# A change to a kernel

A Trainium2 kernel in Tile for eight cores. Each change is traced through the code before it is run; then its result is given, and at the end why.

## The inputs

From the reference program:

~~~python
D_MODEL = 1024
BATCH = 1
SEQ = 1024
DEPTH = 1
D_MIX = D_MODEL
M_HEADS = 4
M_DH = 96
M_W = M_HEADS * M_DH
M_CHUNK = 64
M_CONV = 4
A_HEADS = 6
A_KV = 2
A_DH = 64
A_W = A_HEADS * A_DH
A_KVW = A_KV * A_DH
WINDOW = 128
S_HEADS = 4
S_DH = 64
S_W = S_HEADS * S_DH
S_BLOCK = 128
EPS = 1e-6
SPLITS = (M_W, M_W, M_HEADS, M_HEADS, M_W,
          A_W, A_KVW, A_KVW, A_W,
          S_W, S_W, S_W, S_W)
N_IN = int(sum(SPLITS))
OFFSETS = tuple(int(o) for o in np.cumsum(SPLITS)[:-1])
kernel_name = "hymba_style_mlstm_swa_stickbreak"
_drawn_inputs = setup_float32
def setup_float32(seed: int = 0) -> dict:
    key = jax.random.key(0)
    ks = jax.random.split(key, 20)
    nrm = jax.random.normal
    f32 = jnp.float32
    d = D_MODEL
    return {
        "x": nrm(ks[0], (BATCH, SEQ, d), f32),
        "c": nrm(ks[1], (BATCH, d), f32),
        "w_mod": nrm(ks[2], (DEPTH, d, 3 * d), f32) * (0.5 * d ** -0.5),
        "b_mod": nrm(ks[3], (DEPTH, 3 * d), f32) * 0.02,
        "g_pre": 1.0 + 0.05 * nrm(ks[4], (DEPTH, d), f32),
        "g_post": 1.0 + 0.05 * nrm(ks[5], (DEPTH, d), f32),
        "w_in": nrm(ks[6], (DEPTH, d, N_IN), f32) * d ** -0.5,
        "m_conv_w": nrm(ks[7], (DEPTH, M_CONV, M_W), f32) * M_CONV ** -0.5,
        "m_conv_b": nrm(ks[8], (DEPTH, M_W), f32) * 0.02,
        "m_wq": nrm(ks[9], (DEPTH, M_HEADS, M_DH, M_DH), f32) * M_DH ** -0.5,
        "m_wk": nrm(ks[10], (DEPTH, M_HEADS, M_DH, M_DH), f32) * M_DH ** -0.5,
        "m_b_i": nrm(ks[11], (DEPTH, M_HEADS), f32) * 0.1,
        "m_b_f": 3.0 + 0.5 * nrm(ks[12], (DEPTH, M_HEADS), f32),
        "m_norm_g": 1.0 + 0.05 * nrm(ks[13], (DEPTH, M_W), f32),
        "m_skip": 1.0 + 0.05 * nrm(ks[14], (DEPTH, M_W), f32),
        "a_sinks": nrm(ks[15], (DEPTH, A_HEADS), f32) * 0.5,
        "w_out": nrm(ks[16], (DEPTH, D_MIX, d), f32) * D_MIX ** -0.5,
    }
def setup_float32(seed=0):
    import zlib
    import numpy as np
    out = dict(_drawn_inputs(seed))
    spreads = {}
    factors = {'g_post': 3.543,
     'm_conv_b': 7.75,
     'm_b_i': 200.0,
     'm_norm_g': 5.603,
     'm_skip': 8.0,
     'a_sinks': 140.601}
    for name, (base, spread) in spreads.items():
        noise = np.random.default_rng([zlib.crc32(name.encode()), seed]).standard_normal(out[name].shape)
        drawn = base * np.exp(spread * noise) if base else spread * noise
        out[name] = __import__('jax').numpy.asarray(drawn.astype(out[name].dtype))
    for name, factor in factors.items():
        out[name] = (out[name] * factor).astype(out[name].dtype)
    return out
def setup_inputs():
    return {k: jnp.asarray(v).astype(jnp.bfloat16) for k, v in setup_float32(0).items()}
~~~

## The kernel

This version passes the check below.

~~~python
import numpy as np
import ml_dtypes
import concourse.bass as bass
from concourse import masks
from concourse import mybir
from concourse.libnrt import PhysicalAddress, logical_to_physical_core_id
from concourse.kernels.custom_comms.operand import get_peer_info
BF = mybir.dt.bfloat16
F32 = mybir.dt.float32
ALU = mybir.AluOpType
ACTF = mybir.ActivationFunctionType
AX = mybir.AxisListType
CORES = ("core_a", "core_b", "hbm")
GROUPS = [list(range(8))]
EPS = 1e-6
SLOPES = [2.0 ** (-8.0 * (n + 1) / 6.0) for n in range(6)]
O_MU, O_MV, O_MI, O_MZ = 0, 384, 768, 776
O_AQ, O_AK, O_AV, O_AZ = 1160, 1544, 1672, 1800
O_SQ, O_SK, O_SV, O_SZ = 2184, 2440, 2696, 2952
def input_shard_spec():
    return {
        "w_mod": (None, CORES, None),
        "c": (None, CORES),
    }
def _peer(arm, r):
    logical = arm.logical - arm.logical % 8 + r
    d = PhysicalAddress.from_phys(logical_to_physical_core_id(logical, arm.node_id_4), node_id=arm.node_id_4)
    mask = get_peer_info(arm.pa, d).peer_dma_mask
    return d, mask, bin(mask).count("1")
def _tables():
    p = np.arange(128)
    tok = 2 * (p % 64) + p // 64
    perm = np.zeros((128, 128), np.float32)
    perm[p, tok] = 1.0
    trin = -(tok[:, None] >= tok[None, :]).astype(np.float32)
    smask = np.zeros((2, 128, 4, 128), np.float32)
    mmask = np.zeros((2, 128, 2, 128), np.float32)
    for h in range(2):
        t = 2 * p + h
        for b in range(2):
            s = 128 * b + tok
            smask[h, :, 1 - b] = np.where(s[:, None] < t[None, :], 0.0, -30000.0)
            mmask[h, :, b] = np.where(s[:, None] <= t[None, :], 0.0, -1e30)
        smask[h, :, 2] = smask[h, :, 0]
    f8 = np.ones((8, 144), np.float32)
    f8[:, 0:8] = np.eye(8)
    f8[:, 8:16] = np.triu(np.ones((8, 8)), 1)
    s2 = np.concatenate([tok, tok + 128])
    rel = (128 + tok[:, None] - s2[None, :]).astype(np.float32)
    ok = (rel >= 0) & (rel < 128)
    relt = np.zeros((2, 128, 256), np.float32)
    relt[0] = np.where(ok & (s2[None, :] >= 128), rel, 1e30)
    relt[1] = np.where(ok, rel, 1e30)
    flg = np.zeros((2, 128, 1), np.float32)
    flg[1] = 1.0
    return dict(
        trin=trin.astype(ml_dtypes.bfloat16), perm=perm, f8=f8,
        smask=smask.reshape(2, 128, 512).astype(ml_dtypes.bfloat16),
        mmask=mmask.reshape(2, 128, 256).astype(ml_dtypes.bfloat16),
        relt=relt.astype(ml_dtypes.bfloat16), flg=flg,
    )
def kernel(tc, ins, outs):
    nc = tc.nc
    V, A, P, T, SP = nc.vector, nc.scalar, nc.gpsimd, nc.tensor, nc.sync
    out = outs[0]
    tabs = {k: nc.inline_tensor(v, name="tab_" + k) for k, v in _tables().items()}
    pid = nc.partition_id()
    h = nc.snap(pid % 2, min_val=0, max_val=1)
    prv = nc.snap((pid + 7) % 8, min_val=0, max_val=7)
    nz = nc.snap((pid + 7) // 8, min_val=0, max_val=1)
    with tc.sbuf_pool(name="sb", bufs=1) as sb, tc.psum_pool(name="ps", bufs=1) as pp:
        def tile(shape, dt, name, bufs=1, tag=None):
            return sb.tile(shape, dt, name=name, tag=tag or name, bufs=bufs)
        cnt = [0]
        def pst(shape, dt=F32, tag="mm", bufs=None):
            cnt[0] += 1
            return pp.tile(shape, dt, name=f"{tag}{cnt[0]}", tag=tag, bufs=bufs or {"mm": 2, "x": 5, "acc": 1}[tag])
        def after(b, a):
            b, a = getattr(b, "ins", b), getattr(a, "ins", a)
            tc.add_manual_dep(b, a.name, mybir.DependencyInfo(mybir.DependencyClass.NoSync, mybir.DependencyReason.DATA), reason="order")
            return b
        ms = tc.manual_schedule()
        ms.__enter__()
        zer = tile([128, 128], BF, "zer")
        zer5 = tile([128, 512], BF, "zer5")
        V.memset(zer5[:], 0.0)
        V.memset(zer[:], 0.0)
        xb2 = tile([128, 2, 1024], BF, "xb2")
        rowsA = tile([32, 128], BF, "rowsA")
        ident_ = tile([128, 128], BF, "ident_")
        ident = ident_[:]
        negones_ = tile([128, 128], BF, "negones_")
        negones = negones_[:]
        V.memset(negones, -1.0)
        rowsG = tile([8, 128], BF, "rowsG")
        r8 = lambda ap: ap.rearrange("o (j p) -> (o j) p", p=128)
        ccol = tile([128, 1], BF, "ccol")
        wm = tile([128, 3072], BF, "wm")
        wmv = ins["w_mod"][0]
        trin_ = tile([128, 128], BF, "trin_")
        trin = trin_[:]
        A.dma_start(out=ccol[:], in_=ins["c"].rearrange("o p -> p o"))
        A.dma_start(out=wm[:, 0:1024], in_=wmv[:, 0:1024])
        A.dma_start(out=wm[:, 1024:2048], in_=wmv[:, 1024:2048])
        A.preload_act_table_set("silu_and_others")
        P.dma_start(out=rowsA[8:32], in_=r8(ins["b_mod"]))
        P.dma_start(out=rowsA[0:8], in_=r8(ins["g_pre"]))
        masks.make_identity(nc, ident)
        rowsB = tile([28, 96], BF, "rowsB")
        P.dma_start(out=rowsB[0:16], in_=ins["m_conv_w"][0].rearrange("k (g c) -> (k g) c", c=96))
        P.dma_start(out=rowsB[16:20], in_=ins["m_conv_b"].rearrange("o (g c) -> (o g) c", c=96))
        P.dma_start(out=rowsB[20:24], in_=ins["m_norm_g"].rearrange("o (g c) -> (o g) c", c=96))
        P.dma_start(out=rowsB[24:28], in_=ins["m_skip"].rearrange("o (g c) -> (o g) c", c=96))
        P.dma_start(out=rowsG[:], in_=r8(ins["g_post"]))
        wi = ins["w_in"][0].rearrange("(k p) c -> p k c", p=128)
        bulk = []
        def bulk_dma(o, i, depth=680000):
            size = 2 if o.dtype == BF else 4
            for n_ in o.shape:
                size *= n_
            d = SP.dma_start(out=o, in_=i)
            ahead = 0
            for d0, s0 in reversed(bulk):
                if ahead >= depth:
                    tc.add_manual_dep(d.ins, d0.ins.name, mybir.DependencyInfo(mybir.DependencyClass.Sync, mybir.DependencyReason.DATA), reason="bulk depth")
                    break
                ahead += s0
            bulk.append((d, size))
        def xload(b, who):
            xv = ins["x"][0, bass.ds(who * 128, 128)].rearrange("(t h) d -> h t d", h=2)
            for hh in range(2):
                bulk_dma(xb2[64 * hh:64 * hh + 64, b], xv[hh])
        xload(1, pid)
        xload(0, prv)
        def wload(name, c0, n, parts=2):
            w = tile([128, 8, n], BF, name)
            st = 8 // parts
            for a in range(parts):
                bulk_dma(w[:, st * a:st * a + st], wi[:, st * a:st * a + st, c0:c0 + n])
            return w
        bif = tile([128, 2, 4], BF, "bif")
        wG = wload("wG", O_MI, 8, 1)
        wS = wload("wS", O_SQ, 512, 8)
        flg = tile([128, 1], F32, "flg")
        bulk_dma(flg[:], tabs["flg"][bass.ds(nz, 1)].rearrange("o p c -> (o p) c"))
        f8 = tile([8, 144], F32, "f8")
        bulk_dma(f8[:], tabs["f8"][:, :])
        ident8, stril8, ones8 = f8[:, 0:8], f8[:, 8:16], f8[:, 16:144]
        erow = f8[:, 16:144]
        perm = tile([128, 128], F32, "perm")
        bulk_dma(perm[:], tabs["perm"][:, :])
        wMu = wload("wMu", O_MU, 384, 4)
        wqk = tile([96, 2, 4, 96], BF, "wqk")
        bulk_dma(wqk[:, 0], ins["m_wq"][0].rearrange("g d e -> d g e"))
        bulk_dma(wqk[:, 1], ins["m_wk"][0].rearrange("g d e -> d g e"))
        wMv = wload("wMn", O_MV, 384, 4)
        relt = tile([128, 256], BF, "relt")
        bulk_dma(relt[:], tabs["relt"][bass.ds(nz, 1)].rearrange("o p c -> (o p) c"))
        snk = tile([128, 6], BF, "snk")
        bulk_dma(snk[:], ins["a_sinks"][0:1, :].partition_broadcast(128).rearrange("p o f -> p (o f)"))
        mmask = tile([128, 2, 128], BF, "mmask")
        bulk_dma(mmask[:], tabs["mmask"][bass.ds(h, 1)].rearrange("o p (b t) -> (o p) b t", b=2))
        wA = wload("wA", O_AQ, 640, 4)
        wSv = wload("wSv", O_SV, 256, 2)
        bulk_dma(wm[:, 2048:3072], wmv[:, 2048:3072])
        wZm = wload("wZm", O_MZ, 384, 4)
        wZs = wload("wZs", O_SZ, 256, 2)
        wZa = wload("wZa", O_AZ, 384, 4)
        smask = tile([128, 4, 128], BF, "smask")
        bulk_dma(smask[:], tabs["smask"][bass.ds(h, 1)].rearrange("o p (b t) -> (o p) b t", b=4))
        bulk_dma(trin, tabs["trin"][:, :])
        wo = ins["w_out"][0]
        wo_as = tile([128, 5, 1024], BF, "wo_as")
        wo_m = tile([96, 4, 1024], BF, "wo_m")
        wov = wo[384:1024].rearrange("(b p) d -> p b d", p=128)
        wov2 = wo[0:384].rearrange("(g p) d -> p g d", p=96)
        for b in range(5):
            bulk_dma(wo_as[:, b:b + 1], wov[:, b:b + 1], 200000)
        for gg in range(4):
            bulk_dma(wo_m[:, gg:gg + 1], wov2[:, gg:gg + 1], 200000)
        mhalf = tile([128, 4], F32, "mhalf")
        V.memset(mhalf[:], -0.5)
        gmod = tile([128, 8], F32, "gmod")
        epsc = tile([128, 1], F32, "epsc")
        V.memset(epsc[:], EPS)
        onesr = tile([128, 128], F32, "onesr")
        V.memset(onesr[:], 1.0)
        onesb = tile([128, 128], BF, "onesb")
        V.memset(onesb[:], 1.0)
        vMs = tile([128, 8, 97], BF, "vMs")
        V.memset(vMs[:, :, 96:97], 1.0)
        moda = tile([128, 8, 16], F32, "moda")
        gMs, gMr = [tile([128, 8, 2], F32, n) for n in ("gMs", "gMr")]
        qkMs, qkMr = [tile([96, 8, 192], BF, n) for n in ("qkMs", "qkMr")]
        vMr = tile([128, 8, 97], BF, "vMr")
        qkSs, qkSr = [tile([64, 8, 192], BF, n) for n in ("qkSs", "qkSr")]
        vSs, vSr = [tile([128, 8, 40], F32, n) for n in ("vSs", "vSr")]
        ymS, ymr = [tile([96, 8, 64], BF, n) for n in ("ymS", "ymr")]
        ysS, ysr = [tile([128, 8, 64], BF, n) for n in ("ysS", "ysr")]
        shared = [moda, gMr, qkMr, vMr, qkSr, vSr, ymr, ysr]
        cc_ctx = tc.collective(replica_groups=GROUPS, shared_outs=[s_[:] for s_ in shared], sems=8)
        cc = cc_ctx.__enter__()
        def coll(k, out_ap, in_ap, **pat):
            inc = cc.remote_dma_broadcast_einops(out_ap, in_ap, remote_sem=cc.sems[k], **pat)
            trig = cc.last_trigger
            cc.wait_inc(cc.sems[k], inc, acquire=[out_ap])
            return trig
        A2A = dict(rearrange="R p S f -> S p R f")
        S = {}
        def keep_warm(n, tag="acc"):
            if S.get("live") is not None:
                live = S["live"]
                for _ in range(n):
                    T.matmul(live, zer[:], zer5[:, 0:live.shape[1]], start=False, stop=False, skip_group_check=True)
                return
            warm = pst([128, 512], tag=tag)
            for _ in range(n):
                T.matmul(warm[:], zer[:], zer5[:], start=True, stop=True, skip_group_check=True)
        keep_warm(6)
        A.activation(ccol[:], ccol[:], ACTF.Silu)
        A.preload_act_table_set("natural_log_exp_and_others")
        tps = pst([128, 32], BF)
        T.transpose(tps[:], rowsA[:], ident[0:32, 0:32])
        colA = tile([128, 32], F32, "colA")
        V.tensor_copy(colA[:], tps[:])
        V.tensor_scalar(colA[:, 8:32], colA[:, 8:32], 0.125, None, ALU.mult)
        V.tensor_scalar(colA[:, 16:24], colA[:, 16:24], 0.125, None, ALU.add)
        mps = pst([128, 16])
        for j in range(16):
            T.matmul(mps[:, j:j + 1], wm[:, 128 * j:128 * (j + 1)], ccol[:], start=True, stop=True)
        junk = tile([128, 1024], BF, "junk")
        ssx = tile([128, 3], F32, "ssx")
        rx = tile([128, 2], F32, "rx")
        xn = tile([128, 2, 1024], BF, "xn")
        KD = 5
        xo = [pst([128, KD, 128], BF, tag="x"), pst([128, 8 - KD, 128], BF, tag="x")]
        tl = {1: [xo[k // KD][:, k % KD] for k in range(8)]}
        modm = tile([128, 16], F32, "modm")
        hT = tile([128, 8, 2, 128], BF, "hT")
        gs = tile([128, 8], F32, "gs")
        modf = tile([128, 16], F32, "modf")
        def norm1(b):
            if b == 0:
                A.activation(junk[:], xb2[:, b], ACTF.Square, accum_out=ssx[:, b:b + 1])
            else:
                A.activation(junk[:, 0:640], xb2[:, b, 0:640], ACTF.Square, accum_out=ssx[:, b:b + 1])
                V.scalar_tensor_tensor(junk[:, 640:1024], xb2[:, b, 640:1024], 1.0, xb2[:, b, 640:1024], ALU.mult, ALU.mult, accum_out=ssx[:, 2:3])
                V.tensor_tensor(ssx[:, b:b + 1], ssx[:, b:b + 1], ssx[:, 2:3], ALU.add)
            A.activation(rx[:, b:b + 1], ssx[:, b:b + 1], ACTF.Ln, bias=epsc[:], scale=1.0 / 1024)
            A.activation(rx[:, b:b + 1], rx[:, b:b + 1], ACTF.Exp, scale=-0.5)
        def norm2(b):
            V.tensor_scalar(xn[:, b], xb2[:, b], rx[:, b:b + 1], None, ALU.mult)
        def norm3(b, tiles):
            for k in range(8):
                T.transpose(tiles[k], xn[:, b, 128 * k:128 * (k + 1)], ident)
        def modulate(b, tiles, ks, act):
            for k in ks:
                if act:
                    A.activation(hT[:, k, b], tiles[k], ACTF.Identity, bias=modf[:, k:k + 1], scale=gs[:, k:k + 1])
                else:
                    V.tensor_scalar(hT[:, k, b], tiles[k], gs[:, k:k + 1], modf[:, k:k + 1], ALU.mult, ALU.add)
        V.tensor_tensor(modm[:], mps[:], colA[:, 8:24], ALU.add)
        norm1(1)
        tpb = pst([96, 28], BF)
        T.transpose(tpb[:], rowsB[:], ident[0:28, 0:28])
        tpg = pst([128, 8], BF)
        T.transpose(tpg[:], rowsG[:], ident[0:8, 0:8])
        keep_warm(2)
        cdiag = tile([96, 4, 4, 96], BF, "cdiag")
        def cdiags(gg):
            P.tensor_tensor(cdiag[:, gg], ident[0:96, 0:96].unsqueeze(1).to_broadcast([96, 4, 96]), cw[:, gg].unsqueeze(2).to_broadcast([96, 4, 96]), ALU.mult)
        coll(0, moda[:], modm[:], repeat="R p f -> S p R f")
        P.dma_start(out=bif[:, 0], in_=ins["m_b_i"][0:1, :].partition_broadcast(128).rearrange("p o f -> p (o f)"))
        P.dma_start(out=bif[:, 1], in_=ins["m_b_f"][0:1, :].partition_broadcast(128).rearrange("p o f -> p (o f)"))
        V.tensor_scalar(xn[:, 1], xb2[:, 1], rx[:, 1:2], None, ALU.mult)
        colB = tile([96, 28], F32, "colB")
        V.tensor_copy(colB[:], tpb[:])
        V.tensor_scalar(colB[:, 20:24], colB[:, 20:24], 0.5, None, ALU.mult)
        V.tensor_scalar(colB[:, 24:28], colB[:, 24:28], 0.25, None, ALU.mult)
        cw = colB[:, 0:16].rearrange("p (k g) -> p g k", k=4)
        colG = tile([128, 8], BF, "colG")
        V.tensor_copy(colG[:], tpg[:])
        norm3(1, tl[1])
        norm1(0)
        cdiags(0)
        keep_warm(5)
        V.tensor_reduce(modf[:], moda[:].rearrange("p r f -> p f r"), AX.X, ALU.add)
        V.tensor_tensor(gs[:], modf[:, 8:16], colA[:, 0:8], ALU.mult)
        modulate(1, tl[1], range(0, KD), False)
        modulate(1, tl[1], range(KD, 8), True)
        def proj(ps, lhs, rhs):
            for k in range(8):
                T.matmul(ps, lhs(k), rhs(k), start=(k == 0), stop=(k == 7))
        own = lambda k: hT[:, k, 1]
        both = lambda k: hT[:, k].rearrange("p b t -> p (b t)")
        gh = lambda ap: ap.rearrange("p (g h) f -> p g h f", h=2)
        hU = tile([128, 8, 2, 66], BF, "hU")
        def prev_t():
            xp = [pst([128, KD, 128], BF, tag="x"), pst([128, 8 - KD, 128], BF, tag="x")]
            tl[0] = [xp[k // KD][:, k % KD] for k in range(8)]
            norm3(0, tl[0])
        def g_proj():
            psg = pst([128, 8])
            proj(psg[:], own, lambda k: wG[:, k])
            gsrc = psg[:].rearrange("p (q g) -> p g q", q=2).unsqueeze(2).to_broadcast([128, 4, 2, 2])
            bsrc = bif[:].rearrange("p q g -> p g q").unsqueeze(2).to_broadcast([128, 4, 2, 2])
            V.tensor_tensor(gh(gMs[:]), gsrc, bsrc, ALU.add)
            coll(1, gMr[:], gMs[:], **A2A)
        def mv_proj():
            S["n"] = psn = pst([128, 384])
            proj(psn[:], own, lambda k: wMv[:, k])
        def mv_evict():
            A.copy(gh(vMs[:])[:, :, 0, 0:96], S["n"][:].rearrange("p (g w) -> p g w", g=4))
        def hu_own():
            V.tensor_copy(hU[:, :, :, 2:66], hT[:, :, 1].rearrange("p k (q t) -> p k q t", q=2))
        def prev_d():
            modulate(0, tl[0], range(0, KD), False)
        def prev_a():
            modulate(0, tl[0], range(KD, 8), True)
        def hu_halo():
            V.tensor_scalar(hU[:, :, :, 0:2], hT[:, :, 0].rearrange("p k (q t) -> p k q t", q=2)[:, :, :, 62:64], flg[:], None, ALU.mult)
        qkv = qkSs[:].rearrange("p (b e h) f -> p b e h f", e=2, h=2)
        def sq_proj():
            S["sq"] = psq_ = pst([128, 2, 128], tag="x")
            for b in range(2):
                proj(psq_[:, b], lambda k: wS[:, k, 128 * b:128 * b + 128], own)
        def sk_proj():
            S["sk"] = psk_ = pst([128, 2, 128], tag="x")
            for b in range(2):
                proj(psk_[:, b], lambda k: wS[:, k, 256 + 128 * b:256 + 128 * b + 128], own)
        def sq_evict():
            for e in range(2):
                rows = slice(64 * e, 64 * e + 64)
                A.copy(qkv[:, :, e, :, 128:192], S["sq"][rows].rearrange("p b (h t) -> p b h t", h=2))
        def sk_evict():
            for e in range(2):
                rows = slice(64 * e, 64 * e + 64)
                V.tensor_scalar(qkv[:, :, e, 0, 0:128], S["sk"][rows], 0.125, None, ALU.mult)
            V.tensor_copy(gh(qkSs[:])[:, :, 1, 0:128], gh(qkSs[:])[:, :, 0, 0:128])
            coll(4, qkSr[:], qkSs[:], **A2A)
        def sv_proj():
            S["sv"] = psv = pst([128, 256])
            proj(psv[:], own, lambda k: wSv[:, k])
        def sv_evict():
            A.copy(gh(vSs[:, :, 0:32].bitcast(BF)), S["sv"][:].rearrange("p (g w) -> p g w", g=4).unsqueeze(2).to_broadcast([128, 4, 2, 64]))
            coll(5, vSr[:], vSs[:], **A2A)
        def g_gate():
            gps = pst([128, 8])
            for j in range(8):
                T.matmul(gps[:, j:j + 1], wm[:, 2048 + 128 * j:2048 + 128 * (j + 1)], ccol[:], start=True, stop=True)
            V.tensor_tensor(vSs[:, :, 32:40], gps[:].unsqueeze(1).to_broadcast([128, 8, 8]), colA[:, 24:32].unsqueeze(1).to_broadcast([128, 8, 8]), ALU.add)
        NP = 4
        PW = 1024 // NP
        zts = [tile([128, 7, PW], BF, f"zt{q}", tag=("wS", "zt1", "zt2", "zt3")[q]) for q in range(NP)]
        yf = tile([8, 128], F32, "yf")
        yc = tile([8, 128], F32, "yc")
        li = tile([8, 128], F32, "li")
        nlf = tile([8, 128], F32, "nlf")
        nB = tile([8, 128], F32, "nB")
        av_ = tile([8, 128], F32, "av_")
        Mg = tile([8, 128], F32, "Mg")
        nBh = tile([8, 64], F32, "nBh")
        Mh = tile([8, 64], F32, "Mh")
        blk = tile([8, 8, 64], F32, "blk")
        msc = tile([1, 9], F32, "msc")
        mm_ = tile([8, 64], F32, "mm_")
        Mrow = tile([128, 4, 128], F32, "Mrow")
        acol = tile([128, 12], F32, "acol")
        emn = tile([128, 4], F32, "emn")
        argd = tile([128, 2, 4, 128], F32, "argd", tag="xn")
        half_t = lambda ap: ap.rearrange("r (t q) -> r q t", q=2)[:, bass.ds(h, 1), :].rearrange("r o t -> r (o t)")
        def gate0():
            S["g"] = gps = pst([8, 2, 128])
            for q in range(2):
                T.matmul(gps[:, q], gMr[:, :, q], perm[:], start=True, stop=True)
        def gate1():
            gps = S["g"]
            A.activation(yc[:], gps[:, 1], ACTF.Exp, scale=-1.0)
            A.activation(yc[:], yc[:], ACTF.Ln, bias=1.0)
            V.tensor_scalar(yf[:], gps[:, 1], -1.0, None, ALU.mult)
            V.tensor_copy(li[:], gps[:, 0])
            V.memset(msc[:, 0:1], 0.0)
        def gate2():
            V.scalar_tensor_tensor(nlf[:], yf[:], 40.0, yc[:], ALU.max, ALU.min)
            V.tensor_tensor_scan(nB[:], ones8, nlf[:], 0.0, ALU.mult, ALU.add)
            ops_ = pst([8, 1])
            T.matmul(ops_[:], stril8, nB[:, 127:128], start=True, stop=True)
            V.scalar_tensor_tensor(av_[:], nB[:], ops_[:], li[:], ALU.add, ALU.add)
            V.tensor_tensor_scan(Mg[:], ones8, av_[:], -1e30, ALU.mult, ALU.max)
            V.tensor_scalar(nBh[:], half_t(nB[:]), ops_[:], None, ALU.add)
        def gate3():
            mps1 = pst([1, 8])
            T.matmul(mps1[:], Mg[:, 127:128], ident8, start=True, stop=True)
            V.tensor_tensor_scan(msc[:, 1:9], ones8[0:1, 0:8], mps1[:], 0.0, ALU.mult, ALU.max)
        def gate4():
            mps2 = pst([8, 1])
            T.matmul(mps2[:], msc[:, 0:8], onesr[0:1, 0:1], start=True, stop=True)
            V.tensor_scalar(Mh[:], half_t(Mg[:]), mps2[:], None, ALU.max)
            V.tensor_tensor(mm_[:], Mh[:], nBh[:], ALU.subtract)
        def gate5():
            V.tensor_tensor(blk[:], Mh[:].unsqueeze(1).to_broadcast([8, 8, 64]), ident8.unsqueeze(2).to_broadcast([8, 8, 64]), ALU.mult)
            mrp = pst([128, 8, 64], tag="x")
            T.matmul(mrp[:].rearrange("p r t -> p (r t)"), erow[:, 0:128], blk[:].rearrange("p r t -> p (r t)"), start=True, stop=True)
            aps = pst([128, 16], tag="x")
            for q in range(2):
                T.matmul(aps[64 * q:64 * q + 64, 0:8], av_[:].rearrange("r (t q) -> r q t", q=2)[:, q], ident8, start=True, stop=True)
                T.matmul(aps[64 * q:64 * q + 64, 8:12], mm_[:], ident8.rearrange("k (i q) -> k q i", q=2)[:, q], start=True, stop=True)
            A.copy(Mrow[:].rearrange("p i t -> p (i t)"), mrp[:].rearrange("p r t -> p (r t)"))
            V.tensor_copy(acol[:], aps[:, 0:12])
            V.tensor_scalar(emn[:], acol[:, 8:12], -1.0, 40.0, ALU.mult, ALU.min)
        def gate6():
            for b in range(2):
                V.scalar_tensor_tensor(argd[:, b], Mrow[:], -1.0, mmask[:, b].unsqueeze(1).to_broadcast([128, 4, 128]), ALU.mult, ALU.add)
        uT = tile([96, 4, 3, 66], BF, "uT")
        cu = tile([96, 4, 128], BF, "cu")
        cue = tile([96, 4, 128], F32, "cue")
        U = {}
        def u_head(gg):
            if gg % 2 == 0:
                U[gg // 2] = pst([96, 2, 2, 66], tag="x")
            proj(U[gg // 2][:, gg % 2], lambda k: wMu[:, k, 96 * gg:96 * gg + 96], lambda k: hU[:, k])
        def u_evict(b):
            A.copy(uT[:, 2 * b:2 * b + 2, 0:2], U[b][:])
        def u_shift():
            V.tensor_copy(uT[:, :, 2, 0:65], uT[:, :, 0, 1:66])
        def conv(b):
            if b == 0:
                U["c"] = psc = pst([96, 4, 128])
                T.matmul(psc[:], rowsB[:], ident[0:28, 16:20].unsqueeze(2).to_broadcast([28, 4, 128]), start=True, stop=False, skip_group_check=True)
            psc = U["c"]
            for gg in (2 * b, 2 * b + 1):
                for kk in range(4):
                    o = 2 + (kk - 3) // 2
                    c = (kk + 1) % 2
                    T.matmul(psc[:, gg], cdiag[:, gg, kk], uT[:, gg, c:c + 2, o:o + 64], start=False, stop=(kk == 3), skip_group_check=True)
        def conv_act():
            A.activation(cue[:], U["c"][:], ACTF.Tanh, scale=0.5)
        def conv_fin():
            V.scalar_tensor_tensor(cu[:], cue[:], 1.0, U["c"][:], ALU.add, ALU.mult)
        def qk_mm():
            U["q"] = pst([96, 4, 128], tag="x")
            U["k"] = pst([96, 4, 128], tag="x")
            for gg in range(4):
                T.matmul(U["q"][:, gg], wqk[:, 0, gg], cu[:, gg], start=True, stop=True)
            for gg in range(4):
                T.matmul(U["k"][:, gg], wqk[:, 1, gg], cu[:, gg], start=True, stop=True)
        def qk_evict():
            A.activation(gh(qkMs[:])[:, :, :, 128:192], U["q"][:].rearrange("p g (h t) -> p g h t", h=2), ACTF.Identity, scale=float(0.5 * 96 ** -0.5))
        def qk_evict2():
            V.tensor_scalar(gh(qkMs[:])[:, :, 0, 0:128], U["k"][:], 0.5, None, ALU.mult)
            V.tensor_copy(gh(qkMs[:])[:, :, 1, 0:128], gh(qkMs[:])[:, :, 0, 0:128])
            coll(3, qkMr[:], qkMs[:], **A2A)
        LAY = (
            ((7, 0, 384, 128), (6, 128, 384, 128), (5, 256, 256, 256)),
            ((4, 0, 256, 256), (2, 256, 128, 256)),
            ((2, 0, 384, 128), (3, 128, 128, 384)),
            ((1, 0, 0, 512),),
            ((0, 0, 0, 512),),
        )
        OFF = {7: (0, 128), 6: (128, 128), 5: (256, 256), 4: (512, 256), 2: (768, 384), 3: (1152, 384), 1: (1536, 512), 0: (2048, 512)}
        WHERE = {}
        for b_, ent in enumerate(LAY):
            for j_, o_, c_, n_ in ent:
                WHERE.setdefault(j_, []).append((b_, o_, c_, n_))
        spb = tile([128, 2560], BF, "spb")
        atb = tile([128, 2560], BF, "atb")
        spt = {j: spb[:, o:o + n] for j, (o, n) in OFF.items()}
        att = {j: atb[:, o:o + n] for j, (o, n) in OFF.items()}
        X = {}
        accs = tile([128, 2, 512], BF, "accs")
        p76 = tile([128, 128], BF, "p76")
        vS2 = tile([128, 8, 2, 64], BF, "vS2")
        def st_z(b):
            X[b] = x_ = pst([128, 512], tag="x")
            if b == 0:
                T.matmul(x_[:], ident, smask[:].rearrange("p b t -> p (b t)"), start=True, stop=False, skip_group_check=True)
            elif b <= 2:
                T.matmul(x_[:], zer[:], zer5[:], start=True, stop=False, skip_group_check=True)
            for j, o, c, n in LAY[b]:
                T.matmul(x_[:, o:o + n], qkSr[:, j, 0:128], qkSr[:, c // 64:(c + n) // 64, 128:192], start=(b > 2), stop=False, skip_group_check=True)
                if b > 0 and c == 128 * (j // 2):
                    T.matmul(x_[:, o:o + 128], ident, smask[:, 1 - j % 2], start=False, stop=False, skip_group_check=True)
        def st_sp(b):
            A.activation(spb[:, 512 * b:512 * b + 512], X[b][:], ACTF.Softplus)
        def suffix_mm(j, lhs, rhs, c0):
            for b, o, c, n in WHERE[j]:
                lo = max(c, c0)
                if lo < c + n:
                    T.matmul(X[b][:, o + lo - c:o + n], lhs, rhs[:, lo - c0:c + n - c0], start=False, stop=False, skip_group_check=True)
        def st_t(b):
            if b == 0:
                for j in (7, 6, 5):
                    suffix_mm(j, trin, spt[j], 128 * (j // 2))
                suffix_mm(6, negones, spt[7], 384)
                suffix_mm(5, negones, p76[:], 384)
            elif b == 1:
                suffix_mm(4, trin, spt[4], 256)
                suffix_mm(4, negones, spt[5], 256)
                suffix_mm(4, negones, p76[:], 384)
            elif b == 2:
                for j in (3, 2):
                    suffix_mm(j, trin, spt[j], 128)
                    suffix_mm(j, negones, accs[:, 0, 256:512], 256)
                suffix_mm(2, negones, spt[3], 128)
            elif b == 3:
                suffix_mm(1, trin, spt[1], 0)
                suffix_mm(1, negones, accs[:, 1, 128:512], 128)
            else:
                suffix_mm(0, trin, spt[0], 0)
                suffix_mm(0, negones, accs[:, 1, 128:512], 128)
                suffix_mm(0, negones, spt[1], 0)
        def st_acc(gi):
            if gi == 0:
                V.tensor_tensor(p76[:], spt[7], spt[6], ALU.add)
            elif gi == 1:
                V.tensor_tensor(accs[:, 0, 256:512], spt[5], spt[4], ALU.add)
                V.tensor_tensor(accs[:, 0, 384:512], accs[:, 0, 384:512], p76[:], ALU.add)
            else:
                V.tensor_tensor(accs[:, 1, 128:512], spt[3], spt[2], ALU.add)
                V.tensor_tensor(accs[:, 1, 256:512], accs[:, 1, 256:512], accs[:, 0, 256:512], ALU.add)
        def st_a(b):
            A.activation(atb[:, 512 * b:512 * b + 512], X[b][:], ACTF.Exp)
        def st_v(gi):
            if gi == 0:
                S["av"] = pst([128, 512], tag="acc")
                S["live"] = S["av"][:]
                T.matmul(S["av"][:], zer[:], zer5[:], start=True, stop=False, skip_group_check=True)
            for j in ((7, 6, 5, 4), (3, 2), (1, 0))[gi]:
                T.matmul(S["av"][:, 128 * (j // 2):512], vS2[:, j].rearrange("p d c -> p (d c)"), att[j], start=False, stop=(j == 0), skip_group_check=True)
            if gi == 2:
                S["live"] = None
        def tab_sp():
            A.preload_act_table_set("softplus")
        def tab_exp():
            A.preload_act_table_set("exp_and_others")
        def vm_send():
            V.tensor_copy(gh(vMs[:])[:, :, 1, 0:96], gh(vMs[:])[:, :, 0, 0:96])
            coll(2, vMr[:], vMs[:], **A2A)
        def zt_clear(q):
            P.memset(zts[q][:], 0.0)
        def st_vdup():
            P.tensor_copy(vS2[:], vSr[:, :, 0:32].bitcast(BF).unsqueeze(2).to_broadcast([128, 8, 2, 64]))
        def st_out():
            A.activation(ysS[:].rearrange("p r t -> p (r t)"), S["av"][:], ACTF.Copy, scale=0.5)
            coll(7, ysr[:], ysS[:], **A2A)
        Pm = {}
        ssm = tile([128, 4], F32, "ssm")
        dab = tile([128, 4], F32, "dab")
        jk2 = tile([128, 4, 96], F32, "jk2")
        hn = tile([128, 4, 96], BF, "hn")
        ec = tile([128, 6], F32, "ec")
        def ml_d(j):
            S["D", j] = D = tile([128, 128], BF, f"D{j}")
            A.activation(D[:], argd[:, j % 2, j // 2], ACTF.Exp, bias=acol[:, j:j + 1])
        def ml_f(i):
            if i == 0:
                V.tensor_tensor(ec[:].rearrange("p (i b) -> p i b", b=2), acol[:, 0:6].rearrange("p (i b) -> p i b", b=2), Mrow[:, 1:4, 0:1].to_broadcast([128, 3, 2]), ALU.subtract)
                A.activation(ec[:], ec[:], ACTF.Exp)
            n = 384 - 128 * i
            S["F", i] = F = tile([128, n], F32, f"F{i}")
            A.activation(F[:], Mrow[:].rearrange("p i t -> p (i t)")[:, 512 - n:512], ACTF.Exp, bias=Mrow[:, i + 1, 0:1], scale=-1.0)
        def ml_p(j):
            i = j // 2
            c0 = 128 * i
            n = 512 - c0
            ps = pst([128, 512], tag="x")
            T.matmul(ps[:, 0:n], qkMr[:, j, 0:128], qkMr[:, c0 // 64:8, 128:192], start=True, stop=True)
            Pm[j] = tile([128, 512], BF, f"Pm{j}")
            V.tensor_tensor(Pm[j][:, c0:c0 + 128], ps[:, 0:128], S["D", j][:], ALU.mult)
            if n > 128:
                V.scalar_tensor_tensor(Pm[j][:, c0 + 128:512], ps[:, 128:n], ec[:, j:j + 1], S["F", i][:], ALU.mult, ALU.mult)
        def ml_num(i):
            if i == 0:
                S["num"] = pst([128, 4, 97], tag="acc")
                S["live"] = S["num"][:].rearrange("p i c -> p (i c)")
                T.matmul(S["live"], zer[:], zer5[:, 0:388], start=True, stop=False, skip_group_check=True)
            num = S["num"]
            for j in range(2 * i + 2):
                T.matmul(num[:, i], Pm[j][:, 128 * i:128 * i + 128], vMr[:, j], start=False, stop=(j == 2 * i + 1), skip_group_check=True)
            if i == 3:
                S["live"] = None
        def ml_norm():
            num = S["num"]
            A.activation(jk2[:], num[:, :, 0:96], ACTF.Square)
            V.tensor_reduce(ssm[:], jk2[:], AX.X, ALU.add)
        def ml_norm2():
            num = S["num"]
            V.tensor_copy(dab[:], num[:, :, 96])
            V.scalar_tensor_tensor(dab[:], dab[:], -1.0, dab[:], ALU.mult, ALU.max)
            V.tensor_tensor(dab[:], dab[:], emn[:], ALU.max)
            V.tensor_tensor(dab[:], dab[:], dab[:], ALU.mult)
            V.tensor_scalar(dab[:], dab[:], EPS, None, ALU.mult)
        def ml_norm3():
            V.scalar_tensor_tensor(ssm[:], ssm[:], 1.0 / 96, dab[:], ALU.mult, ALU.add)
            P.tensor_tensor(ssm[:], ssm[:], mhalf[:, 0:4], ALU.pow)
        def ml_out():
            V.tensor_tensor(hn[:], S["num"][:, :, 0:96], ssm[:].unsqueeze(2).to_broadcast([128, 4, 96]), ALU.mult)
        def ml_out2():
            hps = pst([96, 4, 128], BF)
            for i in range(4):
                T.transpose(hps[:, i], hn[:, i], ident)
            V.tensor_copy(ymS[:].rearrange("p r t -> p (r t)"), hps[:].rearrange("p i t -> p (i t)"))
            coll(6, ymr[:], ymS[:], **A2A)
        qA = tile([128, 3, 128], BF, "qA")
        kA = tile([128, 2, 256], BF, "kA")
        avN = tile([128, 2, 128], BF, "avN")
        snf = tile([128, 6], F32, "snf")
        Sf = tile([128, 6, 256], F32, "Sf", tag="wMu")
        mx = tile([128, 6], F32, "mx")
        sbias = tile([128, 6, 256], F32, "sbias")
        ngm = tile([128, 6], F32, "ngm")
        es = tile([128, 6], F32, "es")
        Pa = tile([128, 6, 256], BF, "Pa")
        sums = tile([128, 6], F32, "sums")
        PT = tile([128, 6, 2, 128], BF, "PT", tag="wSv")
        ya = tile([128, 3, 128], BF, "ya")
        def sw_q():
            S["swq"] = psq = pst([128, 3, 128])
            for b in range(3):
                proj(psq[:, b], lambda k: wA[:, k, 128 * b:128 * b + 128], own)
        def sw_qe():
            A.activation(qA[:], S["swq"][:], ACTF.Identity, scale=0.125)
        def sw_k():
            S["swk"] = psk = pst([128, 256])
            proj(psk[:], lambda k: wA[:, k, 384:512], both)
        def sw_ke():
            for kv in range(2):
                V.tensor_copy(kA[64 * kv:64 * kv + 64, kv], S["swk"][64 * kv:64 * kv + 64])
            for kv in range(2):
                P.tensor_copy(kA[64 - 64 * kv:128 - 64 * kv, kv], kA[64 * kv:64 * kv + 64, kv])
        def sw_v():
            S["swv"] = psav = pst([128, 2, 128])
            for b in range(2):
                proj(psav[:, b], lambda k: hT[:, k, b], lambda k: wA[:, k, 512:640])
        def sw_ve():
            A.activation(avN[:], S["swv"][:], ACTF.Copy, scale=0.5)
        def sw_s(n):
            b, e = n // 2, n % 2
            ps = pst([128, 256], tag="x")
            rows = slice(64 * e, 64 * e + 64)
            T.matmul(ps[:], qA[rows, b], kA[rows, n // 3], start=True, stop=True)
            V.tensor_tensor_reduce(Sf[:, n], ps[:], sbias[:, n], 1.0, snf[:, n:n + 1], ALU.add, ALU.max, mx[:, n:n + 1])
        def sw_b(n):
            P.tensor_scalar(sbias[:, n], relt[:], float(-SLOPES[n]), None, ALU.mult)
        def sw_max0():
            V.tensor_copy(snf[:], snk[:])
        def sw_max2():
            V.tensor_scalar(ngm[:], mx[:], -1.0, None, ALU.mult)
            V.tensor_tensor(es[:], snf[:], mx[:], ALU.subtract)
        def sw_e(a):
            for n in range(3 * a, 3 * a + 3):
                A.activation(Pa[:, n], Sf[:, n], ACTF.Exp, bias=ngm[:, n:n + 1], accum_out=sums[:, n:n + 1])
            if a:
                A.activation(es[:], es[:], ACTF.Exp)
        def sw_n():
            V.tensor_tensor(sums[:], sums[:], es[:], ALU.add)
            V.reciprocal(sums[:], sums[:])
        def sw_t(b):
            S["tp", b] = tp = pst([128, 2, 2, 128], BF)
            for e in range(2):
                for kb in range(2):
                    T.transpose(tp[:, e, kb], Pa[:, 2 * b + e, 128 * kb:128 * kb + 128], ident)
        def sw_te(b):
            V.tensor_copy(PT[:, 2 * b:2 * b + 2], S["tp", b][:])
        yan = tile([128, 6, 64], BF, "yan")
        def sw_v2():
            psa = pst([128, 6, 64])
            for n in range(6):
                kv = n // 3
                for kb in range(2):
                    T.matmul(psa[:, n], PT[:, n, kb], avN[:, kb, 64 * kv:64 * kv + 64], start=(kb == 0), stop=(kb == 1))
            S["psa"] = psa
        def sw_y():
            V.tensor_tensor(yan[:], S["psa"][:], sums[:].unsqueeze(2).to_broadcast([128, 6, 64]), ALU.mult)
        def sw_o():
            S["ya"] = psb = pst([128, 3, 128], BF)
            for b in range(3):
                T.transpose(psb[:, b], yan[:, 2 * b:2 * b + 2].rearrange("p n d -> p (n d)"), ident)
        zM = tile([96, 4, 128], BF, "zM")
        zA = tile([128, 3, 128], BF, "zA")
        zS = tile([128, 2, 128], BF, "zS")
        skc = tile([96, 4, 128], BF, "skc")
        ngz = tile([96, 4, 128], BF, "ngz")
        skz = tile([96, 4, 128], BF, "skz")
        ym = tile([96, 4, 128], BF, "ym")
        ys = tile([128, 2, 128], BF, "ys")
        def z_proj(name, shape, w, n, m):
            S[name] = ps = pst(shape, tag="x")
            for b in range(n):
                proj(ps[:, b], lambda k: w[:, k, m * b:m * b + m], own)
        def z_act(name, shape):
            S[name, "e"] = e = tile(shape, F32, name + "e")
            A.activation(e[:], S[name][:], ACTF.Tanh, scale=0.5)
        def z_fin(name, z):
            V.scalar_tensor_tensor(z[:], S[name, "e"][:], 1.0, S[name][:], ALU.add, ALU.mult)
        def sk_pre():
            P.tensor_tensor(skc[:], cu[:], colB[:, 24:28].unsqueeze(2).to_broadcast([96, 4, 128]), ALU.mult)
        def ya_fin():
            V.tensor_tensor(ya[:], S["ya"][:], zA[:], ALU.mult)
        def emn_exp():
            A.activation(emn[:], emn[:], ACTF.Exp)
        def ym_pre():
            P.tensor_tensor(skz[:], skc[:], zM[:], ALU.mult)
            P.tensor_tensor(ngz[:], zM[:], colB[:, 20:24].unsqueeze(2).to_broadcast([96, 4, 128]), ALU.mult)
        def ym_fin():
            V.tensor_tensor(ym[:], ymr[:].rearrange("p (g h) t -> p g (h t)", h=2), ngz[:], ALU.mult)
            V.tensor_tensor(ym[:], ym[:], skz[:], ALU.add)
        def ys_fin():
            for e in range(2):
                rows = slice(64 * e, 64 * e + 64)
                yv = ysr[rows].rearrange("p (b e h) t -> p b e h t", e=2, h=2)[:, :, e]
                V.tensor_tensor(ys[rows].rearrange("p b (h t) -> p b h t", h=2), yv, zS[rows].rearrange("p b (h t) -> p b h t", h=2), ALU.mult)
        ggc = tile([128, 8], F32, "ggc")
        ggr = tile([128, 1024], F32, "ggr")
        ggd = tc.dram_tile([1024], F32, name="ggd")
        def gg_pre():
            V.tensor_reduce(gmod[:], vSr[:, :, 32:40].rearrange("p r f -> p f r"), AX.X, ALU.add)
            P.tensor_tensor(ggc[:], gmod[:], colG[:], ALU.mult)
        def gg_dma():
            SP.dma_start(out=ggd[:].rearrange("(j p) -> p j", p=128), in_=ggc[:])
            SP.dma_start(out=ggr[:], in_=ggd[:].unsqueeze(0).partition_broadcast(128).rearrange("p o f -> p (o f)"))
        fin = tile([128, 1024], BF, "fin")
        so = tile([128, 3], F32, "so")
        ro = tile([128, 1], F32, "ro")
        yg = tile([128, 1024], F32, "yg", tag="wm")
        first = [True, True]
        def o_alloc():
            S["po"] = [pst([128, 512], tag="x") for _ in range(2)]
        def out_mm(items, halves, last):
            po = S["po"]
            for half in halves:
                for n_, (l, r) in enumerate(items):
                    T.matmul(po[half][:], l, r[:, 512 * half:512 * half + 512], start=first[half], stop=(last and n_ == len(items) - 1), skip_group_check=True)
                    first[half] = False
        def o_m(halves=(0, 1), last=False):
            out_mm([(ym[:, gg], wo_m[:, gg]) for gg in range(4)], halves, last)
        def o_s(halves=(0, 1), last=False):
            out_mm([(ys[:, b], wo_as[:, 3 + b]) for b in range(2)], halves, last)
        def o_a(halves=(0, 1), last=False):
            out_mm([(ya[:, b], wo_as[:, b]) for b in range(3)], halves, last)
        def zM_proj():
            z_proj("zM", [96, 4, 128], wZm, 4, 96)
        def zS_proj():
            z_proj("zS", [128, 2, 128], wZs, 2, 128)
        def zA_proj():
            z_proj("zA", [128, 3, 128], wZa, 3, 128)
        def zM_act():
            z_act("zM", [96, 4, 128])
        def zS_act():
            z_act("zS", [128, 2, 128])
        def zA_act():
            z_act("zA", [128, 3, 128])
        def zM_fin():
            z_fin("zM", zM)
        def zS_fin():
            z_fin("zS", zS)
        def zA_fin():
            z_fin("zA", zA)
        norm2(0)
        g_proj()
        hu_own()
        cdiags(1)
        sq_proj()
        prev_t()
        prev_d()
        prev_a()
        hu_halo()
        sk_proj()
        sq_evict()
        sk_evict()
        gate0()
        gate1()
        tab_exp()
        u_head(0)
        u_head(1)
        cdiags(2)
        u_evict(0)
        gate2()
        u_head(2)
        cdiags(3)
        gate3()
        u_head(3)
        u_evict(1)
        u_shift()
        gate4()
        sw_b(0)
        sw_b(1)
        sw_b(2)
        sw_b(3)
        sw_b(4)
        sw_b(5)
        conv(0)
        conv(1)
        conv_act()
        mv_proj()
        mv_evict()
        conv_fin()
        qk_mm()
        gate5()
        qk_evict()
        qk_evict2()
        vm_send()
        sw_max0()
        gate6()
        sw_k()
        sw_ke()
        sw_q()
        sw_qe()
        ml_f(0)
        emn_exp()
        ml_d(0)
        ml_d(1)
        sw_s(0)
        sw_s(1)
        sw_s(2)
        g_gate()
        sv_proj()
        sv_evict()
        sw_s(3)
        sw_s(4)
        sw_s(5)
        zt_clear(0)
        zt_clear(1)
        zt_clear(2)
        zt_clear(3)
        sw_max2()
        ml_f(1)
        ml_d(2)
        ml_d(3)
        ml_p(0)
        ml_p(1)
        sw_v()
        sw_ve()
        ml_f(2)
        ml_d(4)
        ml_d(5)
        sw_e(0)
        ml_p(2)
        ml_p(3)
        ml_d(6)
        ml_d(7)
        sw_e(1)
        ml_num(0)
        zS_proj()
        zS_act()
        ml_p(4)
        ml_p(5)
        sw_t(0)
        sw_te(0)
        ml_num(1)
        zM_proj()
        zM_act()
        ml_p(6)
        ml_p(7)
        zS_fin()
        ml_num(2)
        ml_num(3)
        tab_sp()
        ml_norm2()
        ml_norm()
        ml_norm3()
        zM_fin()
        sw_n()
        sw_t(1)
        sw_te(1)
        st_z(0)
        st_sp(0)
        ml_out()
        st_z(1)
        st_sp(1)
        ml_out2()
        sk_pre()
        ym_pre()
        zA_proj()
        zA_act()
        zA_fin()
        st_z(2)
        st_sp(2)
        sw_t(2)
        sw_te(2)
        sw_v2()
        sw_y()
        st_z(3)
        st_sp(3)
        st_z(4)
        st_sp(4)
        tab_exp()
        st_vdup()
        sw_o()
        ya_fin()
        st_acc(0)
        st_t(0)
        st_acc(1)
        st_t(1)
        st_a(0)
        st_t(2)
        st_a(1)
        st_a(2)
        st_acc(2)
        st_t(3)
        st_a(3)
        st_t(4)
        st_a(4)
        ym_fin()
        gg_pre()
        gg_dma()
        st_v(0)
        st_v(1)
        st_v(2)
        st_out()
        o_alloc()
        o_m()
        o_a((0, 1))
        keep_warm(3)
        ys_fin()
        o_s((0,), True)
        po = S["po"]
        o_s((1,), True)
        A.activation(junk[:, 0:512], po[0][:], ACTF.Square, scale=1.0 / 32, accum_out=so[:, 0:1])
        V.tensor_scalar(so[:, 2:3], so[:, 0:1], EPS, None, ALU.add)
        V.tensor_tensor(yg[:, 0:512], po[0][:], ggr[:, 0:512], ALU.mult)
        A.activation(junk[:, 512:1024], po[1][:], ACTF.Square, scale=1.0 / 32, accum_out=so[:, 1:2])
        V.tensor_tensor(ro[:], so[:, 2:3], so[:, 1:2], ALU.add)
        P.tensor_tensor(ro[:], ro[:], mhalf[:, 0:1], ALU.pow)
        V.tensor_tensor(yg[:, 512:1024], po[1][:], ggr[:, 512:1024], ALU.mult)
        for q in range(NP):
            cs = slice(PW * q, PW * q + PW)
            V.scalar_tensor_tensor(fin[:, cs], yg[:, cs], ro[:], xb2[:, 1, cs], ALU.mult, ALU.add)
        cc_ctx.__exit__(None, None, None)
        ms.__exit__(None, None, None)
        with tc.collective(replica_groups=GROUPS, shared_outs=[z_[:] for z_ in zts], sems=NP) as cf:
            for arm in tc.SwitchCoreId([mybir.EngineType.Pool], n=128):
                r = arm.logical % 8
                if r != 0:
                    d, mask, _ = _peer(arm, 0)
                    for q in range(NP):
                        cf.remote_dma(zts[q][:, r - 1], fin[:, PW * q:PW * q + PW], remote_sem=cf.sems[q], pid=d.pnc, routing_id=d.rid, dma_engine_mask=mask)
                else:
                    cf.wait_entry_barrier(synchronizes=[])
                    total = sum(_peer(arm, q)[2] for q in range(1, 8))
                    for q in range(NP):
                        cf.wait_inc(cf.sems[q], total, acquire=[zts[q][:]])
        ov = out[0].rearrange("(r t h) d -> h t r d", r=8, h=2)
        for q in range(NP):
            cs = slice(PW * q, PW * q + PW)
            if q % 2 == 0:
                cs2 = slice(PW * q, PW * q + 2 * PW)
                SP.dma_start(out=ov[0][:, 0, cs2], in_=fin[0:64, cs2])
                A.dma_start(out=ov[1][:, 0, cs2], in_=fin[64:128, cs2])
            SP.dma_start(out=ov[0][:, 1:8, cs], in_=zts[q][0:64])
            A.dma_start(out=ov[1][:, 1:8, cs], in_=zts[q][64:128])
~~~

## The check

Each version is built for the chip and then run in the instruction-level simulator with its race detector on. The run must end, and the outputs must be finite and agree with the reference within bounds. A version can fail by a data race, a semaphore race, a deadlock, NaN or inf, wrong values, a read of memory that it has not written, or a refusal by the build. The simulator fills memory that was never written with NaN and refuses most reads of bytes that still belong to an earlier tile. Tile gives a tile its slot at its first write; tiles of one tag take their slots in the order in which the code first writes them, while other ready work may be reordered; a deadlock over slots is found when the kernel is built.

## Change 1, to the kernel above

~~~diff
--- before.py
+++ after.py
@@ -840,6 +840,8 @@
         ml_d(6)
         ml_d(7)
         sw_e(1)
+        zA_proj()
+        zA_act()
         ml_num(0)
         zS_proj()
         zS_act()
@@ -871,8 +873,6 @@
         ml_out2()
         sk_pre()
         ym_pre()
-        zA_proj()
-        zA_act()
         zA_fin()
         st_z(2)
         st_sp(2)
@@ -911,7 +911,6 @@
         o_alloc()
         o_m()
         o_a((0, 1))
-        keep_warm(3)
         ys_fin()
         o_s((0,), True)
         po = S["po"]
~~~

### Trace

1. Hunk 1 inserts `zA_proj()` and `zA_act()` after `sw_e(1)` and before `ml_num(0)`. It touches one PSUM tile of tag "x" (5 slots), `wZa`, `hT` and the SBUF tile `zAe`. Hunk 2 deletes the same two calls after `ym_pre()`; `zA_fin()` stays there. Hunk 3 deletes `keep_warm(3)` after `o_a((0, 1))`, which touches tag "acc" (1 slot), `zer` and `zer5`.

2. Are the operands written before the moved read? `proj(ps[:, b], lambda k: w[:, k, m * b:m * b + m], own)` reads `wZa`, written by four `bulk_dma` pieces on SP, and `hT[:, k, 1]`, written by `modulate(1, ...)` much earlier. `wZa` is its own tag, so its loads wait for no slot; through the depth edges they wait for earlier bulk loads. PE may wait longer for `wZa`, but nothing that feeds those loads depends on PE's later work. Tile generates the RAW wait. Closed.

3. PSUM shape: [128, 3, 128] F32 is 1536 bytes, within a 2 KiB bank. The three groups b = 0, 1, 2 run one after another, each with k = 0 as start and k = 7 as stop. The Trainium skill's PSUM page says a start clears the bits of the whole bank but not the data; each earlier group is finished by then, so its sums survive. Closed.

4. The main suspicion: is there a slot cycle in tag "x", since the zA tile now lives from before `ml_num(0)` until `zA_fin`? The x tiles first written in that span are zA, zS, p4, p5, zM, p6, p7, X0, X1; then `zA_fin`, and X2, X3, X4.

5. If slots were handed out strictly in rotation, p6 would be the fifth after zA and would need its slot. DVE has p6's multiply ahead of `zA_fin`, so that would be a cycle. Is allocation a rotation? In the kernel before the change the order is zS, p4, p5, zM, p6, p7: p7 is fifth after zS, while `zS_fin()` follows `ml_p(7)` on DVE. Also X0, X1, zA, X2, X3, X4 puts X4 on X0's slot, though X0 is last read by `st_a(0)`, after `st_z(4)` in PE's order via `st_t(0)`. Rotation would deadlock there, and that version builds. A slot therefore comes from the free ones.

6. Counting with a free pool, in code order. At zA: p2 and p3 have been read by their DVE multiplies, so 1 is live. zS: 2. p4, p5: 4. Both are read within `ml_p(4)`, `ml_p(5)`, so back to 2. zM: 3. p6, p7: 5, exactly the limit. After their multiplies: 3. `zS_fin` leaves 2, `zM_fin` leaves 1. X0, X1: 3. `zA_fin` leaves 2. X2, X3, X4: 5. No sixth tile is asked for.

7. Do the releases close a cycle? p6 and p7 can wait for DVE's reads of p4 and p5, which precede them on DVE and need only `S["D", j]`, `ec`, `F` and PE results already issued. One of X2 to X4 waits for `zA_fin`; DVE reaches it after the `ml_out2` copy, whose PE transposes precede `st_z(2)`. `zA_fin` also needs `zA_act`, now earlier on ACT. Closed. After `st_a`, `o_alloc` takes two slots when all five are released, as before.

8. `zA_act` writes `zAe` through `A.activation(e[:], ..., ACTF.Tanh, scale=0.5)`. Its tag `zAe` is shared with nothing, so its longer life costs no slot. `zA_fin` reads `S["zA", "e"]` and `S["zA"]`; no line between overwrites either key (`sw_o` sets "ya"). The bank stays with zA until then, so no other engine writes it. Closed.

9. Activation tables: the skill's ScalarE page puts exp and tanh in `exp_and_others`. The new place follows `sw_e(1)`'s Exp and precedes `tab_sp()`, so Tanh no longer falls between Softplus calls. Values are unchanged.

10. Hunk 3: at that place `S["live"]` is None, set by `st_v(2)`, so the call allocated a fresh "acc" tile and wrote zero products nobody reads. No increment or wait was tied to it. `o_s` still waits for `ys_fin` through `ys`, and the open `po` groups sit in x banks. No later tile uses "acc". Only PE warmth is lost.

11. Collectives: sends and `wait_inc` calls are unchanged in number and order. The added PE and ACT wait for `wZa` depends only on local loads, so no cross-core cycle arises.

12. The riskiest access is p7 with zA, zS and zM all live. It closes at exactly five tiles, because `V.tensor_tensor(Pm[j]...` and the multiply after it release p4 and p5 first. The forecast is a pass; the residual doubt is the slot allocation.

Verdict before the run: it passes the check (chance of passing: 90 in 100).

### Result

The version passed the check.

## Why change 1 passed

A near version deadlocked:

~~~text
concourse.bass_interp.DeadlockException: Deadlock detected!
Tile x60_1017 (needed by I-1018, InstMatmult from kernel.py::293) is waiting for a slot of tag 'x' of pool 'ps' (bufs=5); all of that tag's slots are held by x51_951, x52_958, x54_976, x57_1002, x58_1006.
If the tiles on a line above must be live at the same time, raise bufs= for their tag or give some of them another tag.
Core 0, ins I-1019, InstMatmult from kernel.py::293 deadlocked waiting for instruction I-1018, InstMatmult from kernel.py::293 to start in instruction I-1019
[cut]
~~~

From that version to this one:

~~~diff
--- before.py
+++ after.py
@@ -841,4 +841,6 @@
         ml_d(7)
         sw_e(1)
+        zA_proj()
+        zA_act()
         ml_num(0)
         zS_proj()
@@ -872,4 +874,5 @@
         sk_pre()
         ym_pre()
+        zA_fin()
         st_z(2)
         st_sp(2)
@@ -886,7 +889,4 @@
         sw_o()
         ya_fin()
-        zA_proj()
-        zA_act()
-        zA_fin()
         st_acc(0)
         st_t(0)
~~~

The tag "x" has five slots, and one place that fills all five is `st_z(4)`. X0 to X4 must all be live together: `st_a(b)` is the last reader of each, and on PE `st_t(b)` comes after all five `st_z` calls. zA must therefore be released before the fifth of them. `zA_fin()`, its last reader, stands before `st_z(2)`. Counting live tiles gives five at p6 and p7 (zA, zS, zM, p6, p7), three at X0 and X1, two after `zA_fin()`, and five at X4. No wait for a slot leads back to itself.

The near version called `zA_proj()` after `ya_fin()`, with X0 to X4 unreleased. Counting `pst` names back from zA as x60 gives the message's holders: X0 x51, X1 x52, X2 x54, X3 x57, X4 x58, while 53, 55, 56 and 59 are "mm" tiles. I-1018, the first zA matmul, needs a sixth slot. It stands ahead of `st_t(0)` on PE, so no `st_a` can free one, and I-1019 waits behind it. The rule, five live tiles for tag "x", comes from `"x": 5` and the message. In the near version `ya_fin` would also read `zA` before `zA_fin` writes it; not run.

On a chip. No chip run of this version is shown, and a pass in the simulator leaves that open.

The trace in hindsight. The forecast was right, and for the cause that holds. Steps 5 to 7 decided it: rotation is ruled out by the earlier order, the free-slot count never passes five, and the wait of X4 for `zA_fin` closes because DVE reaches that call without needing X4. Recounted: 1536 bytes for zA, live counts 1, 2, 4, 2, 3, 5, 3, 2, 1, 3, 2, 5. One clause of step 10 is false: a wait was tied to `keep_warm(3)`, since its fresh tile needed the one "acc" slot, which the copy in `st_out()` releases. Dropping that wait only lets PE go on sooner, so the step's conclusion stands. The pass settles the slot doubt that step 12 left open. Step 12 names p7 as riskiest; the near run shows that the full house at X4, treated in step 7, is an equally tight place.

To carry over. When a call that takes a PSUM tile is moved, count the live tiles of its tag at each later first write, and check that the last reader of each slot to be reused needs nothing that stands behind the waiting matmul on PE.
